# A change to a kernel

A Trainium2 kernel in raw Bass. Each change is traced through the code before it is run; then its result is given, and at the end why.

## The inputs

From the reference program:

~~~python
D_MODEL = 2048
BATCH = 1
SEQ = 1024
DEPTH = 1
DEC_BATCH = 8
DEC_SEQ = 16
PAST_LEN = 2048
CHUNK = 64
D_MIX = D_MODEL
D_GROUP = D_MIX // 4
ATT_HEADS = 8
ATT_DH = D_GROUP // ATT_HEADS
BAND = 8
REL_CLIP = 128
ML_HEADS = 4
ML_DH = D_GROUP // ML_HEADS
CONV_W = 3
S5_GROUP_CH = 16
S5_GROUPS = D_GROUP // S5_GROUP_CH
S5_STATE = 64
NORM_EPS = 1e-6
SPLITS = (D_GROUP,) * 4 + (D_GROUP,) * 5 + (2 * ML_HEADS,) + (D_GROUP,) * 4 + (D_GROUP,) * 2
D_IN = 15 * D_GROUP + 2 * ML_HEADS
kernel_name = "hybrid_streaming_encoder_step"
~~~

The reference program's inputs, by name, type and shape:

~~~text
x_prompt: float32 [1, 1024, 2048]
x_sample: float32 [8, 16, 2048]
cache_attn_k: float32 [1, 8, 512, 8, 64]
cache_attn_v: float32 [1, 8, 512, 8, 64]
state_mlstm_C: float32 [1, 8, 4, 128, 128]
state_mlstm_n: float32 [1, 8, 4, 128]
state_mlstm_m: float32 [1, 8, 4]
state_conv: float32 [1, 8, 2, 512]
state_s5_re: float32 [1, 8, 32, 64]
state_s5_im: float32 [1, 8, 32, 64]
norm_g: float32 [1, 2048]
w_in: float32 [1, 2048, 7688]
w_out: float32 [1, 2048, 2048]
attn_rel_bias: float32 [1, 8, 257]
mlstm_b_if: float32 [1, 8]
conv_w: float32 [1, 3, 512]
s5_A_re: float32 [1, 32, 64]
s5_A_im: float32 [1, 32, 64]
s5_log_dt: float32 [1, 32]
s5_B_re: float32 [1, 32, 64, 16]
s5_B_im: float32 [1, 32, 64, 16]
s5_C_re: float32 [1, 32, 16, 64]
s5_C_im: float32 [1, 32, 16, 64]
s5_D: float32 [1, 512]
s5_w_glu: float32 [1, 512, 512]
s5_b_glu: float32 [1, 512]
final_norm_g: float32 [2048]
~~~

## The kernel

This version passes the check below. Parts that the changes do not touch are left out, as marked.

~~~python
import concourse.bass as bass
from concourse import mybir
from contextlib import ExitStack
D = 2048
NP, NSTR, DT = 1024, 8, 16
NS = NSTR * DT
NT = NP + NS
TT = NT // 128
KT = D // 128
GC = NT // 3
BAND_KEYS = 640
SK = 512 + DT
LC = 8
NCP = NP // LC
NCS = NS // LC
NC = NCP + NCS
# ... lines 17 to 28 left out
def encoder_program(nc, x_all, x_t, w_in_t, w_gate, w_out_t, g_in, g_out, bias_p, bias_s, b_if, m_init,
# ... lines 30 to 39 left out
    ds = bass.ds
# ... lines 41 to 46 left out
    gS5 = dram("s5_gelu", [4, 128, LC * NC])
    kd = dram("s5_kernels", [8, 16, 15 * 16])
    top = ExitStack()
    with top:
        def sem(name):
            return top.enter_context(nc.semaphore(name))
        def sb(stack, name, shape, dt=F):
            return stack.enter_context(nc.sbuf_tensor(name, shape, dt))
# ... lines 55 to 75 left out
        ident = sb(top, "ident", [128, 128])
# ... lines 77 to 83 left out
        PW = sb(top, "PW", [128, 2, LC + 1, 16])
# ... lines 85 to 87 left out
        X = top.enter_context(nc.psum_tensor("X", [128, 5, 512], F))
# ... lines 89 to 142 left out
        st3 = ExitStack()
        kT = [sb(st3, "kT0", [128, 4, 512])]
        vc = sb(st3, "vc", [128, 4, 512])
        kT.append(sb(st3, "kT1", [128, 4, 512]))
        skn = sb(st3, "skn", [128, 4, DT])
        sbias = sb(st3, "sbias", [128, SK])
        sS = sb(st3, "sS", [128, SK])
        sPT = sb(st3, "sPT", [128, 512])
        sPN = sb(st3, "sPN", [DT, 128])
        sq = sb(st3, "sq", [128, 4, NS])
        sz = sb(st3, "sz", [128, 4, NS])
# ... lines 154 to 163 stand in the diff
        Kpad = sb(st4, "Kpad", [128, 2, 15 * 16])
        u8 = sb(st4, "u8", [128, 8, NC])
        Wc = sb(st4, "Wc", [128, 2, 4, LC + 1, 16])
        Vt = sb(st4, "Vt", [128, 2, 4, LC, 16])
        VT = sb(st4, "VT", [128, 2, 4, 128])
        Tz = sb(st4, "Tz", [128, 8, 128])
        T1 = sb(st4, "T1", [128, 8, NC])
        E5 = sb(st4, "E5", [128, 2, 4, NCP + 1])
        XS = sb(st4, "XS", [128, 2, 4, NC])
        BC = sb(st4, "BC", [128, 2, 2, 4, 16])
        w5 = sb(st4, "w5", [128, 4 * (LC + 1) * 16])
# ... lines 175 to 202 left out
        qm = sb(st5f, "qm", [128, NSTR * (128 + DT)])
# ... lines 204 to 220 left out
        cus = sb(st6c, "cus", [128, NSTR, DT + 2])
# ... lines 222 to 229 left out
        for kh in range(2):
# ... lines 231 to 233 left out
        for kh in range(2):
# ... lines 235 to 252 left out
        s_add = sem("s_add")
# ... lines 254 to 260 left out
        y_done = sem("y_done")
        ay_stored = sem("ay_stored")
        ss_in = sem("ss_in")
        kc_in, vc_in = sem("kc_in"), sem("vc_in")
        kq_done = sem("kq_done")
        vt_mm = sem("vt_mm")
        vt_ev = sem("vt_ev")
        vn_in = sem("vn_in")
        ss_mm = sem("ss_mm")
# ... lines 270 to 275 left out
        pt_ev = sem("pt_ev")
        so_mm = sem("so_mm")
        sy_done = sem("sy_done")
# ... lines 279 to 347 left out
        def gemm_segs(step, steps, tiles):
            cuts = steps if isinstance(steps, tuple) else [n * 6 * tiles // steps for n in range(steps + 1)]
            for s in range(cuts[step], cuts[step + 1]):
                yield s // 6, (s % 6) // 3, s % 3
# ... lines 352 to 374 left out
        def head_rows(a):
            return slice(64 * a, 64 * a + 64)
        def input_places(ri, st):
            if st < 3:
                return ((ri, NC * st, slice(0, NC)),)
            if ri == 0:
                return ((2, 0, slice(0, NC)),)
            return ((0, 3 * NC, slice(0, 64)), (1, 3 * NC, slice(64, NC)))
        def output_place(st, a):
            return X[:, (3 if st < 2 else 1) + a, NC * (st % 2):NC * (st % 2) + NC]
# ... lines 385 to 393 left out
        def conv_in(eng, e, own, f):
# ... lines 395 to 404 left out
            own(e.tensor_copy(cso[:, f], cus[:, :, DT:DT + 2]))
        def conv_taps(e, own, f):
            y = conv_y(f)
            outs = (y[:, 0:NP], rows_of_streams(y))
            for j in range(3):
                for o, x in zip(outs, (cub[:, j:j + NP], cus[:, :, j:j + DT])):
# ... lines 411 to 421 left out
        def _(sp):
# ... lines 423 to 425 left out
            def store_u(T, j, evacs=None):
                sp.wait_ge(evac_done, evacs or 3 * T + j + 4)
                if isinstance(T, int) and T <= T_SU(3, 0):
                    sp.dma_start(uT[T].rearrange("p (i n) -> p i n", i=LC)[:, :, GC // LC * j:GC // LC * (j + 1)],
                                 ev[:, j].rearrange("p (i n) -> p i n", i=LC)).then_inc(u_stored[j], 16)
                else:
                    sp.dma_start(uT[T, :, GC * j:GC * j + GC], ev[:, j]).then_inc(u_stored[j], 16)
            def gemm(T, kh, j, more=True, store=True):
                if j == 0 and more:
                    load_w(T + 1, kh)
                if kh == 1 and store:
                    store_u(T, j)
# ... lines 438 to 440 left out
            def gemms(base, step, steps, tiles, last=False):
                for t, kh, j in gemm_segs(step, steps, tiles):
                    gemm(base + t, kh, j, not (last and t == tiles - 1))
# ... lines 444 to 499 left out
            gemms(2, 0, 1, 3)
# ... lines 501 to 505 left out
            gemms(5, 0, 3, 3)
            gemms(5, 1, 3, 3)
            def load_pair(i):
                sp.wait_ge(s_mm, 8 * i + 1)
                stored(4 + 4 * i + 1)
                sp.dma_start(aq[:, :], uT[4 + 4 * i, :, 0:NP]).then_inc(qk_in, 16)
                sp.dma_start(ak[:, :], uT[5 + 4 * i, :, 0:NP]).then_inc(qk_in, 16)
                sp.wait_ge(s_add, 8 * i + 1)
                sp.dma_start(abias[:, :, :], bias_p[ds(2 * i, 2)].rearrange("h p n -> p h n")).then_inc(ab_in, 16)
                stored(4 + 4 * i + 2)
                sp.dma_start(av[:, :], uT[6 + 4 * i, :, 0:NP]).then_inc(v_in, 16)
            def load_keys(b, s):
                sp.wait_ge(s_mm, 33)
                sp.wait_ge(ss_mm, b)
                sp.dma_start(kT[s][:, :, :], k_cache_t[b]).then_inc(kc_in, 16)
            def attention(i, last):
                sp.wait_ge(ay_stored, 16 * i + 16)
                stored(4 + 4 * i + 3)
                sp.dma_start(az[:, :], uT[7 + 4 * i, :, 0:NP]).then_inc(z_in, 16)
                for g in range(8):
                    gemms(8 + 4 * i, g, 8, 4)
                    if g == 3 and last:
                        for n, dst in ((2, sv), (1, sk)):
                            sp.dma_start(dst[:, :, :], uT[T_ATT(0, n):T_ATT(3, n) + 1:4, :, NP:NT].rearrange("i p n -> p i n")).then_inc(ss_in, 16)
                    if g == 6 and not last:
                        sp.wait_ge(tp_mm, 9 * i + 2)
                        load_pair(i + 1)
                    if g == 6 and last:
                        load_keys(0, 0)
                sp.wait_ge(y_done, 8 * i + 9)
# ... lines 536 to 540 left out
            gemms(5, 2, 3, 3)
            with sp.Fori(0, 3) as i:
# ... lines 543 to 548 left out
            for n, dst in ((0, sq), (3, sz)):
                sp.dma_start(dst[:, :, :], uT[T_ATT(0, n):T_ATT(3, n) + 1:4, :, NP:NT].rearrange("i p n -> p i n")).then_inc(ab_in, 16)
            sp.dma_start(sbias[:, :], bias_s).then_inc(ab_in, 16)
            def load_new_values(b, s):
                sp.dma_start(vnew[s][:, :], vN[ds(b * DT, DT), :]).then_inc(vn_in, 16)
            sp.wait_ge(vt_ev, 1)
            sp.dma_start(vN, sv[:, :, :].rearrange("p h n -> p (h n)")).then_inc(vn_in, 16)
            sp.wait_ge(vn_in, 16)
            load_new_values(0, 0)
            def streams(i, last):
                for s in range(2):
                    b = 2 * i + s
                    sp.wait_ge(so_mm, 2 * b + 2)
                    sp.dma_start(vc[:, :, :], v_cache[b].rearrange("(t p) n -> p t n", p=128)).then_inc(vc_in, 16)
                    if not (last and s == 1):
                        sp.wait_ge(vn_in, 16 * b + 32)
                        load_new_values(b + 1, 1 - s)
                    if not (last and s == 1):
                        load_keys(b + 1, 1 - s)
                    sp.dma_start(kv_new[i, s], uT[5 + 4 * i + s, :, 512:NT]).then_inc(kv_out, 16)
                    gemms(24 + 2 * i, s, 2, 2)
            with sp.Fori(0, 3) as i:
                streams(i, False)
            streams(3, True)
            sp.wait_ge(sy_done, 9)
            for i in range(4):
                sp.dma_start(yT[i, :, NP:NT], sz[:, i]).then_inc(ay_stored, 16)
            sp.wait_ge(ay_stored, 144)
            sp.wait_ge(so_mm, 19)
            def load_u8(f):
                for t in range(LC):
                    sp.dma_start(u8[16 * t:16 * t + 16, :, :],
                                 uT[f].rearrange("(h c) (i n) -> i c h n", h=8, i=LC)[LC - 1 - t]).then_inc(u8_in, 16)
            def load_toeplitz(f):
                sp.wait_ge(k5_ev, f + 1)
                for st in range(4):
                    sp.dma_start(kd[2 * st:2 * st + 2].rearrange("a c n -> c a n"),
                                 Kpad[32 * st:32 * st + 16, :, :]).then_inc(kd_out, 16)
                sp.wait_ge(kd_out, 64 * f + 64)
                for t in range(LC):
                    sp.dma_start(Tz[16 * t:16 * t + 16, :, :],
                                 kd.rearrange("h c n -> c h n")[:, :, 16 * t:16 * t + 128]).then_inc(tz_in, 16)
            def store_gelu(f):
                for t in range(LC):
                    sp.dma_start(gS5[f].rearrange("(h c) (i n) -> i c h n", h=8, i=LC)[t],
                                 T1[16 * t:16 * t + 16, :, :]).then_inc(g5_stored, 16)
            def load_bc(f):
                sp.dma_start(BC[:, 0], s5_b[:, :, ds(4 * f, 4), :]).then_inc(bc_in, 16)
                sp.dma_start(BC[:, 1], s5_c[:, :, ds(4 * f, 4), :]).then_inc(bc_in, 16)
            def load_s0(f):
                sp.dma_start(s0[:, :, :, :], s5_s0[:, :, ds(4 * f, 4), :]).then_inc(s5_in, 16)
                sp.dma_start(dD[:, :, :], s5_d[:, f]).then_inc(s5_in, 16)
            def load_chunk(c, s):
                sp.wait_ge(my_done, c + 1)
                sp.dma_start(bc[:, s].rearrange("p k h n -> p (k h) n"),
                             rows[:, :, ds(c * 128, 128)].rearrange("k h n -> (k h) n").unsqueeze(0).broadcast_to([128, 8, 128])).then_inc(mq_in[s], 16)
                for n, heads in enumerate((uT[20:24], uT[24:31:2], uT[25:32:2])):
                    sp.dma_start(mqkv[:, s, n], heads[:, :, ds(c * 128, 128)].rearrange("h p n -> p h n")).then_inc(mq_in[s], 16)
            def s5(f, last):
                sp.wait_ge(t1_done, 3 * f + 3)
                load_u8(f)
                gemms(32 + 3 * f, 0, S5_CUTS[f], 3)
                gemms(32 + 3 * f, 1, S5_CUTS[f], 3)
                load_toeplitz(f)
                for n, (t, kh, j) in enumerate(gemm_segs(2, S5_CUTS[f], 3)):
# ... lines 614 to 616 left out
                    gemm(32 + 3 * f + t, kh, j)
                sp.wait_ge(xs_done, f + 2)
                sp.dma_start(s5_last[:, :, ds(4 * f, 4), :], FO[:, :, :, :]).then_inc(g5_stored, 16)
# ... lines 620 to 623 left out
                if last:
                    first, *others = gemm_segs(3, S5_CUTS[f], 3)
                    gemm(32 + 3 * f + first[0], first[1], first[2])
# ... lines 627 to 629 left out
                    for t, kh, j in others:
                        gemm(32 + 3 * f + t, kh, j)
                else:
                    gemms(32 + 3 * f, 3, S5_CUTS[f], 3)
# ... lines 634 to 637 left out
            def mlstm(i):
                for s in range(2):
                    c = 2 * i + s
                    sp.wait_ge(my_done, c + 2)
                    for n in range(2):
                        sp.dma_start(moz[:, n], uT[32 + n:42 + n:3, :, ds(c * 128, 128)].rearrange("h p n -> p h n")).then_inc(mo_in, 16)
                    load_chunk(c + 1, 1 - s)
                    for u in range(3):
                        gemms(44 + 2 * i, 3 * s + u, 6, 2)
                    sp.wait_ge(my_done, c + 3)
                    sp.dma_start(yT[4:8, :, ds(c * 128, 128)].rearrange("h p n -> p h n"), yb[:, :, :]).then_inc(my_stored, 16)
            with sp.Fori(0, 4) as i:
                mlstm(i)
            def pieces(a, b):
                for T, kh, j in tail_segs(a, b):
                    gemm(T, kh, j, T < NTILES - 1, T < T_CF(3, 0))
# ... lines 654 to 783 left out
        def _(pool):
            g = nc.gpsimd
            for s, n in ((w_split, 2), (half0_mm, 1), (bank_full, 3), (evac_done, 5), (gt_act, 1),
                         (u_stored[0], 16), (u_stored[1], 16), (u_stored[2], 16), (s_mm, 1), (s_add, 1),
                         (tp_mm, 1), (tp_evac, 1), (y_done, 1), (ay_stored, 16), (ss_mm, 1), (so_mm, 3), (sy_done, 1),
# ... lines 789 to 792 left out
            g.memset(ident[:, :], 0.0).then_inc(const_done, 1)
# ... lines 794 to 799 left out
            g.affine_select(out=ident[:, :], in_=ident[:, :], compare_op=ALU.not_equal, fill=1.0, base=0,
# ... lines 801 to 805 left out
            g.affine_select(out=bmask[:, :], in_=bmask[:, :], compare_op=ALU.is_ge, fill=0.0, base=0,
                            pattern=[[-DT, NSTR]], channel_multiplier=1).then_inc(const_done, 1)
# ... lines 808 to 810 left out
            g.affine_select(out=mask_s[:, :].rearrange("p (b t) -> p b t", t=DT),
                            in_=mask_s[:, :].rearrange("p (b t) -> p b t", t=DT), compare_op=ALU.is_ge, fill=NEG,
                            base=0, pattern=[[-DT, NSTR], [0, DT]], channel_multiplier=1).then_inc(const_done, 1)
            g.affine_select(out=bmask[:, :], in_=bmask[:, :], compare_op=ALU.is_ge, fill=0.0, base=DT - 1,
                            pattern=[[DT, NSTR]], channel_multiplier=-1).then_inc(const_done, 1)
# ... lines 816 to 834 left out
            with pool.Fori(3, NTILES) as T:
                split(T)
        @block.tensor
        def _(pe):
            mm = nc.tensor.matmul
            tr = nc.tensor.transpose
            def product(kk, j):
                kh, k = kk // 8, kk % 8
                hs = slice(GC * j, GC * j + GC)
                mm(G[:, j, 0:GC], whi[:, kh, k], hhi[:, kk, hs], start=(kk == 0), stop=False)
                mm(G[:, j, 0:GC], whi[:, kh, k], hlo[:, kk, hs], start=False, stop=False)
                return mm(G[:, j, 0:GC], wlo[:, kh, k], hhi[:, kk, hs], start=False, stop=(kk == 15))
            def gemm(T, kh, j):
                if j == 0:
                    pe.wait_ge(w_split, 2 * T + kh + 3)
                if kh == 0:
                    pe.wait_ge(evac_done, 3 * T + j + 1)
                for k in range(8):
                    last = product(8 * kh + k, j)
                if kh == 1:
                    last.then_inc(bank_full, 1)
                elif j == 2:
                    last.then_inc(half0_mm, 1)
            def gemms(base, step, steps, tiles):
                for t, kh, j in gemm_segs(step, steps, tiles):
                    gemm(base + t, kh, j)
            pe.wait_ge(const_done, 13)
            def spread_rstd(p):
                bank = (None, X[:, 3], X[:, 4], G[:, 1])[p]
                for i in range(3):
                    pe.wait_ge(diag_done, 3 * p + i - 1)
                    last = mm(bank[:, 128 * i:128 * i + 128], ones[:, :], diag[:, i], start=True, stop=True)
                last.then_inc(rb_mm, 1)
            def product1(kk, j):
                kh, k = kk // 8, kk % 8
                hs = slice(GC * j, GC * j + GC)
                mm(X[:, 2 + j, 0:GC], w1hi[:, kh, k], hhi[:, kk, hs], start=(kk == 0), stop=False)
                mm(X[:, 2 + j, 0:GC], w1hi[:, kh, k], hlo[:, kk, hs], start=False, stop=False)
                return mm(X[:, 2 + j, 0:GC], w1lo[:, kh, k], hhi[:, kk, hs], start=False, stop=(kk == 15))
            def gate_products(kk, j):
                gs_ = slice(GC * j, GC * j + GC)
                bank = X[0:16, min(j, 1), 0:GC]
                mm(bank, gx[:, kk], hhi[:, kk, gs_], start=(kk == 0), stop=False)
                return mm(bank, gx[:, kk], hlo[:, kk, gs_], start=False, stop=(kk == KT - 1))
# ... lines 879 to 905 left out
            for t, kh, j in gemm_segs(0, 1, 3):
# ... lines 907 to 909 left out
                gemm(2 + t, kh, j)
            pe.wait_ge(gt_act, GATE_R)
            for t in range(TT):
                last = tr(X[:, t // 5, 96 * (t % 5):96 * (t % 5) + 96], gR[0:96, 128 * t:128 * t + 128],
                          ident[0:96, 0:96])
            last.then_inc(gt_mm, 1)
            pe.wait_ge(gt_dve, GATE_DSEL)
            for t in range(TT):
                tr(X[:, 2, 64 + 4 * t:68 + 4 * t], gA[:, 128 * t:128 * t + 128], ident[0:4, 0:4])
            mm(X[:, 2, 0:64], ones4[:, :], dsel[:, :, :].rearrange("p a b -> p (a b)"), start=True, stop=True).then_inc(gt_mm, 1)
            gemms(5, 0, 1, 3)
            pe.wait_ge(gt_dve, GATE_END)
            def scores(i, g):
# ... lines 923 to 925 left out
                pe.wait_ge(s_add, 8 * i + g + 1)
                first = ak[:, 128 * k0:128 * k0 + min(n, 512)]
# ... lines 928 to 930 left out
                mm(X[:, 0, 0:m], q[0:64], first[0:64], start=True, stop=True)
                last = mm(X[:, 1, 0:m], q[64:128], first[64:128], start=True, stop=True)
                if nk == 5:
                    mm(X[:, 2, 0:128], q[0:64], rest[0:64], start=True, stop=True)
                    last = mm(X[:, 3, 0:128], q[64:128], rest[64:128], start=True, stop=True)
                last.then_inc(s_mm, 1)
            def attention(i, last_pair):
                pe.wait_ge(v_in, 16 * i + 16)
                pe.wait_ge(tp_evac, 9 * i + 1)
                pe.wait_ge(y_done, 8 * i + 1)
                for t in range(8):
                    last = tr(X[:, 3 + t // 4, 128 * (t % 4):128 * (t % 4) + 128], av[:, 128 * t:128 * t + 128], ident[:, :])
                last.then_inc(tp_mm, 1)
                for g in range(8):
                    k0, nk = band(g)
                    tg = list(gemm_segs(g, 8, 4))
# ... lines 947 to 950 left out
                    for t, kh, j in tg[:1]:
                        gemm(8 + 4 * i + t, kh, j)
                    pe.wait_ge(p_done, 8 * i + g + 1)
                    pe.wait_ge(tp_evac, 9 * i + g + 2)
                    pe.wait_ge(y_done, 8 * i + g + 1)
                    if 3 <= g < 7:
                        pe.wait_ge(s_add, 8 * i + g + 3)
                    for h in range(2):
                        for t in range(nk):
                            bk, c0 = pslot(h, t)
                            last = tr(X[:, bk, c0:c0 + 128], aS[:, g % 2, h, 128 * t:128 * t + 128], ident[:, :])
                    last.then_inc(tp_mm, 1)
                    for t, kh, j in tg[1:2]:
                        gemm(8 + 4 * i + t, kh, j)
                    for t, kh, j in tg[2:] if g < 7 else ():
                        gemm(8 + 4 * i + t, kh, j)
                    pe.wait_ge(tp_evac, 9 * i + g + 3)
                    for t in range(nk):
                        for h in range(2):
                            last = mm(X[64 * h:64 * h + 64, 4, 0:128], avn[:, k0 + t, 64 * h:64 * h + 64],
                                      aPT[:, BAND_KEYS * h + 128 * t:BAND_KEYS * h + 128 * t + 128], start=(t == 0), stop=(t == nk - 1))
                    last.then_inc(o_mm, 1)
                    for t, kh, j in tg[2:] if g == 7 else ():
                        gemm(8 + 4 * i + t, kh, j)
            scores(0, 0)
            with pe.Fori(0, 3) as i:
                attention(i, False)
            attention(3, True)
            pe.wait_ge(ss_in, 16)
            pe.wait_ge(y_done, 33)
# ... lines 981 to 1036 stand in the diff
                for ri in range(2):
                    for st in range(4):
                        for a in range(2):
                            last = mm(X[32 * st:32 * st + 32, 3 + a, 0:128], Bb[head_rows(a), ri, st],
                                      Wc[head_rows(a), ri, st, 0:LC].rearrange("p j c -> p (j c)"), start=(ri == 0), stop=(ri == 1))
                last.then_inc(k5_mm, 1)
                pe.wait_ge(ab_done, f + 1)
                for ri in range(2):
                    for st in range(4):
                        last = tr(X[:, ri, 128 * st:128 * st + 128], Vt[:, ri, st].rearrange("p t c -> p (t c)"), ident[:, :])
                    last.then_inc(vt5_mm, 1)
                gemms(32 + 3 * f, 1, S5_CUTS[f], 3)
                pe.wait_ge(vt5_ev, 2 * f + 2)
                pe.wait_ge(u8_in, 128 * f + 128)
                for ri in range(2):
                    for st in range(4):
                        for bank, c0, n in input_places(ri, st):
                            for a in range(2):
                                last = mm(X[head_rows(a), bank, c0:c0 + n.stop - n.start], VT[:, ri, st, head_rows(a)],
                                          u8[:, 2 * st + a, n], start=True, stop=True)
                last.then_inc(x5_mm, 1)
# ... lines 1058 to 1071 stand in the diff
                waits()
                for h in range(4):
                    last = tr(X[:, 3, 128 * h:128 * h + 128], qkv[2][:, h], ident[:, :])
                last.then_inc(vn_mm, 1)
                for h in range(4):
                    last = tr(X[:, 4, 128 * h:128 * h + 128], qkv[1][:, h], ident[:, :])
                last.then_inc(kn_mm, 1)
                for h in range(4):
                    last = mm(X[:, 0, 128 * h:128 * h + 128], qkv[1][:, h], qkv[0][:, h], start=True, stop=True)
                last.then_inc(st_mm, 1)
            with pe.Fori(0, 4) as i:
                for s in range(2):
# ... lines 1084 to 1090 left out
                    gemms(44 + 2 * i, 3 * s, 6, 2)
                    ml_front([mqkv[:, s, n] for n in range(3)], waits)
                    gemms(44 + 2 * i, 3 * s + 1, 6, 2)
# ... lines 1094 to 1096 left out
                    for h in range(4):
                        o = X[:, 2 + h // 2, 129 * (h % 2):129 * (h % 2) + 129]
                        mm(o, q2[:, h], CT[:, h], start=True, stop=False)
                        last = mm(o, WT[:, h], vn1[:, h], start=False, stop=True)
                    pe.wait_ge(wk_done, c + 1)
                    for h in range(4):
                        last = mm(X[:, 4 * (h // 2), 129 * (h % 2):129 * (h % 2) + 129], wsk[:, h], vn1[:, h],
                                  start=True, stop=True)
                    last.then_inc(u_mm, 1)
                    gemms(44 + 2 * i, 3 * s + 2, 6, 2)
                    pe.wait_ge(hn_done, c + 2)
                    for h in range(4):
                        last = tr(X[:, 1, 128 * h:128 * h + 128], hn[:, h], ident[:, :])
# ... lines 1110 to 1115 left out
            def pieces(a, b):
                for T, kh, j in tail_segs(a, b):
                    gemm(T, kh, j)
# ... lines 1119 to 1125 left out
            for h in range(4):
# ... lines 1127 to 1133 left out
                for b in (0, 2, 4, 6, 1, 3, 5, 7):
                    pair = slice(32 * (b // 2), 32 * (b // 2) + 32)
                    mm(o[pair], qm[:, 128 * b + 32 * (b // 2):128 * b + 32 * (b // 2) + 32], ct8[h % 2][:, b], start=(b % 2 == 0), stop=False)
                mm(o, WT[:, h], vn1[:, h], start=False, stop=True).then_inc(tp_done, 1)
# ... lines 1138 to 1140 left out
                mm(X[:, 4, 0:NSTR], wsk[:, h], wsm[:, h], start=True, stop=True).then_inc(cn_mm, 1)
                for r in range(4):
                    two = slice(32 * r, 32 * r + 32)
                    places = ((X[:, 2, 258:386], 0, 1), (X[:, 3, 258:386], 1, 2)) if r == 3 else ((pair_bank(r), 0, 2),)
                    for place, e0, e1 in places:
                        last = mm(place, vn1[two, h, 0:128], wkm[two, e0:e1].rearrange("p e k -> p (e k)"), start=True, stop=True)
# ... lines 1147 to 1151 left out
            for h in range(4):
                last = tr(X[:, 1, 128 * h:128 * h + 128], hn[:, h], ident[:, :])
# ... lines 1154 to 1157 left out
            for f in range(4):
                for j in range(3):
                    pe.wait_ge(sg_done, 3 * f + j + 1)
                    for k in range(4):
                        last = mm(X[:, j, 0:GC], wg[:, k, 128 * f:128 * f + 128], gl[:, k, GC * j:GC * j + GC],
# ... lines 1163 to 1168 left out
            with pe.Fori(0, 3) as t:
                for c in range(4):
                    for kh in range(2):
# ... lines 1172 to 1176 left out
                        for a in range(3):
# ... lines 1178 to 1180 left out
                            for k in range(8):
                                kk = 8 * kh + k
                                ysl = slice(128 * a, 128 * a + 128)
                                mm(o, yhi[kh][:, k, ysl], ohi[kh][:, k], start=(kk == 0), stop=False)
                                mm(o, ylo[kh][:, k, ysl], ohi[kh][:, k], start=False, stop=False)
                                last = mm(o, yhi[kh][:, k, ysl], olo[kh][:, k], start=False, stop=(kk == 15))
# ... lines 1187 to 1191 left out
        def _(act):
            fn = nc.scalar.activation
            def evac(T, kh, j, func, scale=1.0):
                if kh == 1:
                    act.wait_ge(bank_full, 3 * T + j + 4)
                    act.wait_ge(u_stored[j], 16 * T + 16)
                    fn(ev[:, j], G[:, j, 0:GC], func, scale=scale).then_inc(evac_done, 1)
            def evacs(base, step, steps, funcs):
                for t, kh, j in gemm_segs(step, steps, len(funcs)):
                    evac(base + t, kh, j, *funcs[t])
            COPY, SILU, SIGM = (ACT.Copy,), (ACT.Silu,), (ACT.Sigmoid,)
# ... lines 1203 to 1208 left out
            def spread_rstd(p):
                bank = (None, X[:, 3], X[:, 4], G[:, 1])[p]
                act.wait_ge(rb_mm, p)
                fn(Rb[p], bank[:, 0:GC], ACT.Copy).then_inc(hhi_done, 1)
            def copy_gates(j):
                act.wait_ge(gt_mm, j + 1)
                fn(gE[:, GC * j:GC * j + GC], X[0:16, 1, 0:GC], ACT.Copy).then_inc(gt_act, 1)
            def high_w0(kh):
                act.wait_ge(wraw[kh], 16)
                fn(whi[:, kh], wr[:, kh], ACT.Copy).then_inc(whi_done, 1)
            def high_w1(kh):
                act.wait_ge(wraw[kh], 32)
                fn(w1hi[:, kh], w1r[:, kh], ACT.Copy).then_inc(whi_done, 1)
            def evac_su_bank(T, j, bank, full):
                act.wait_ge(bank_full, full)
                act.wait_ge(u_stored[j], 16 * T + 16)
                fn(ev[:, j].rearrange("p (i n) -> p n i", i=LC), bank[:, 0:GC].rearrange("p (n i) -> p n i", i=LC),
                   ACT.Copy).then_inc(evac_done, 1)
# ... lines 1227 to 1229 left out
            def evac_tile(T, func):
                for kh in range(2):
                    for j in range(3):
                        evac(T, kh, j, func)
            act.wait_ge(const_done, 7)
            fn(stat[:, 2, 0:1], ident[:, 0:1], ACT.Sqrt)
            high_w0(0)
            for n in range(4 * KT):
# ... lines 1238 to 1242 left out
                fn(hhi[:, k, GC * j:GC * j + GC], x_lo[:, k, GC * j:GC * j + GC], ACT.Copy).then_inc(hhi_done, 1)
# ... lines 1244 to 1263 left out
                if n == 3 * KT + 6:
                    act.wait_ge(half0_mm, 3)
                    act.wait_ge(wraw[0], 48)
                    fn(whi[:, 0], wr[:, 0], ACT.Copy).then_inc(whi_done, 1)
# ... lines 1268 to 1272 left out
            fn(gB[:, :], gA[:, :], ACT.Exp, scale=-1.0).then_inc(gt_act, 1)
# ... lines 1274 to 1278 left out
            fn(gR[32:36, :], gM[:, :], ACT.Exp, scale=-1.0).then_inc(gt_act, 1)
# ... lines 1280 to 1286 left out
            fn(s5k[:, 0], sm[:, 1], ACT.Exp, scale=float(LC)).then_inc(s5a, 1)
            evac_tile(4, ACT.Copy)
# ... lines 1289 to 1301 left out
            def attention(i, last_pair):
                for src, dst in ((k_cache, k_shift), (v_cache, v_shift)):
                    act.dma_start(dst[ds(2 * i, 2)].rearrange("b r n -> r b n"),
                                  src[ds(2 * i, 2), DT:512, :].rearrange("b r n -> r b n")).then_inc(outs_done, 16)
                act.wait_ge(tp_mm, 9 * i + 2)
                fn(avn[:, :, :].rearrange("p a n -> p (a n)"), X[:, 3:5, :].rearrange("p a n -> p (a n)"), ACT.Copy).then_inc(tp_evac, 1)
                for g in range(8):
                    nk = band(g)[1]
                    T, kh = 8 + 4 * i + g // 2, g % 2
                    func = ACT.Silu if g // 2 == 3 and not last_pair else ACT.Copy
# ... lines 1312 to 1315 left out
                    evac(T, kh, 0, func)
                    act.wait_ge(tp_mm, 9 * i + g + 3)
                    pT = aPT[:, :].rearrange("p (h n) -> p h n", h=2)
                    m = 128 * min(nk, 4)
                    last = fn(pT[:, :, 0:m], X[:, 3:5, 0:m], ACT.Copy)
                    if nk == 5:
                        last = fn(pT[:, :, 512:640], X[:, 2, 0:256].rearrange("p (h n) -> p h n", h=2), ACT.Copy)
                    last.then_inc(tp_evac, 1)
                    evac(T, kh, 1, func)
                    evac(T, kh, 2, func)
            exps(0, 0)
            with act.Fori(0, 3) as i:
                attention(i, False)
# ... lines 1329 to 1348 stand in the diff
                    act.wait_ge(vt5_mm, 2 * f + ri + 1)
                    fn(VT[:, ri].rearrange("p s n -> p (s n)"), X[:, ri], ACT.Copy).then_inc(vt5_ev, 1)
                evacs(32 + 3 * f, 1, S5_CUTS[f], [SIGM, SILU, SILU])
                evacs(32 + 3 * f, 2, S5_CUTS[f], [SIGM, SILU, SILU])
                by_head = T1[:, :, :].rearrange("p (s a) n -> p s a n", a=2)
                act.wait_ge(y5_mm, f + 1)
                for a in range(2):
                    fn(by_head[:, 0:2, a], X[:, 3 + a, 0:2 * NC].rearrange("p (s n) -> p s n", s=2), ACT.Gelu_apprx_tanh).then_inc(t1_done, 1)
                fn(by_head[:, 2:4], X[:, 1:3, 0:2 * NC].rearrange("p a (s n) -> p s a n", s=2), ACT.Gelu_apprx_tanh).then_inc(t1_done, 1)
                evacs(32 + 3 * f, 3, S5_CUTS[f], [SIGM, SILU, SILU])
            with act.Fori(0, 4) as i:
                for s in range(2):
# ... lines 1361 to 1363 left out
                    fn(vn1[:, :, 0:128], X[:, 3].rearrange("p (h n) -> p h n", h=4), ACT.Copy).then_inc(vn_done, 1)
# ... lines 1365 to 1368 left out
            def pieces(a, b):
                for T, kh, j in tail_segs(a, b):
                    evac(T, kh, j, ACT.Copy)
            pieces(0, 1)
            act.wait_ge(vn_mm, 9)
            fn(vn1[:, :, 0:128], X[:, 3].rearrange("p (h n) -> p h n", h=4), ACT.Copy).then_inc(vn_done, 1)
# ... lines 1375 to 1390 left out
            def evac_conv(T, j, after):
                act.wait_ge(bank_full, 3 * T + j + 4)
                act.wait_ge(zero_done, after)
                fn(cv[:, 2, GC * j:GC * j + GC], G[:, j, 0:GC], ACT.Copy).then_inc(evac_done, 1)
            for j in range(3):
                evac_conv(T_CF(3, 0), j, conv_read(2))
            def high_y(t, ps):
                for p in ps:
# ... lines 1399 to 1403 left out
                    fn(ypart(yhi, p), yraw(p), ACT.Copy).then_inc(yhi_done, 1)
            def high_w(t, c, kh):
                for p in range(4 * kh, 4 * kh + 4):
# ... lines 1407 to 1411 left out
                    fn(ohi[kh][:, 2 * (p % 4):2 * (p % 4) + 2], orw[:, p % 4], ACT.Copy).then_inc(ohi_done, 1)
# ... lines 1413 to 1425 left out
            for t in range(3):
                for c in range(4):
# ... lines 1428 to 1431 left out
                    for a in range(3):
# ... lines 1433 to 1442 left out
                        elif c == 3:
                            act.wait_ge(ms_done, TT + 6 * t + 2 * a + 2)
                            act.wait_ge(oq_done, 34 + 2 * a)
                            fn(fst[:, a, 6:7], fst[:, a, 3:4], ACT.Sqrt, scale=1.0 / D, bias=fst[:, a, 5:6]).then_inc(rms_done, 1)
                            act.wait_ge(rstd_done, TT + 3 * t + a + 1)
                            own = LAST_COLUMNS[0]
                            fn(fo[:, a, own], fo[:, a, own], ACT.Copy, scale=fst[:, a, 7:8]).then_inc(oq_done, 1)
        @block.vector
        def _(dve):
# ... lines 1452 to 1460 left out
            def spread(t):
                rstd(t)
                dve.wait_ge(rstd_done, t + 1)
                tsc(diag[:, t % 3], ident[:, :], stat[:, 3, t:t + 1], None, MUL).then_inc(diag_done, 1)
# ... lines 1465 to 1470 left out
            def scaled_bank(T, bank):
                dve.wait_ge(bank_full, 4 + T)
                dve.wait_ge(u_stored[0], 16 * T + 16)
                by_step = lambda a: a[:, 0:GC].rearrange("p (n i) -> p n i", i=LC)
                tt(ev[:, 0].rearrange("p (i n) -> p n i", i=LC), by_step(bank), by_step(Rb[3]), MUL).then_inc(block0_scaled, 1)
# ... lines 1476 to 1532 left out
            g(v.memset(gK[:, NP:NT:DT], 0.0))
# ... lines 1534 to 1536 left out
            g(tt(gsm[:, 3, 8:16], gF[:, NP:NT:DT], gsm[:, 0, 8:16], ADD))
            g(tt(gsm[:, 4, 8:16], gsm[:, 3, 8:16], gI[:, NP:NT:DT], MAX))
            g(tt(gA[:, :], gI[:, :], gB[:, :], SUB))
            g(cp(gI[:, NP:NT:DT], gsm[:, 4, 8:16]))
            g(v.memset(gF[:, NP:NT:DT], NEG))
# ... lines 1542 to 1545 left out
            g(cp(gsm[:, 2, 8:16], gM[:, NP + DT - 1:NT:DT]))
            g(cp(gsm[:, 1, 0:8], gB[:, 127:NP:128]))
            g(cp(gsm[:, 1, 8:16], gB[:, NP + DT - 1:NT:DT]))
            g(tt(gB[:, :], gB[:, :], gM[:, :], SUB))
            assert g.count == GATE_ROWS, g.count
            def per_chunk(out, a, small):
                for sl, n, so in ((slice(0, NP), 128, slice(0, 8)), (slice(NP, NT), DT, slice(8, 16))):
# ... lines 1553 to 1580 left out
            c5(tsc(sm[:, 2], sm[:, 5], float(LC), None, MUL))
# ... lines 1582 to 1621 left out
            def add_max(i, g):
# ... lines 1623 to 1633 left out
                last.then_inc(s_add, 1)
                dve.wait_ge(s_add, 8 * i + g + 2)
# ... lines 1636 to 1644 left out
            def attention(i, last_pair):
                for g in range(8):
# ... lines 1647 to 1657 left out
                    tt(az[:, qs], X[:, 4, 0:128], az[:, qs], MUL).then_inc(y_done, 1)
            add_max(0, 0)
            normalise(0, 0)
            with dve.Fori(0, 3) as i:
                attention(i, False)
            attention(3, True)
            dve.wait_ge(ss_in, 32)
            v.memset(qblk[:, :, :], 0.0).then_inc(zero_done, 1)
            dve.wait_ge(zero_done, 1)
            def stream_operands(b):
                bs = ds(b * DT, DT)
# ... lines 1669 to 1678 stand in the diff
                    v.reduce_max(sst[:, 0:1], sS[:, :], AX, negate=True).then_inc(ss_max, 1)
                    dve.wait_ge(ss_e, b + 1)
                    v.reciprocal(sst[:, 2:3], sst[:, 1:2]).then_inc(ss_r, 1)
                    dve.wait_ge(ss_r, b + 1)
# ... lines 1683 to 1697 stand in the diff
            with dve.Fori(0, 4) as f:
                c5 = Chain(dve, s5c, S5_PREP + f * S5_STEPS)
                st4s = ds(4 * f, 4)
                dve.wait_ge(bc_in, 32 * f + 32)
                c5(tsc(BC[:, 1, 1], BC[:, 1, 1], -1.0, None, MUL))
                w = w5[:, 0:64].rearrange("p (s c) -> p s c", s=4)
                Bs = [Bb[:, n, :, 0:16] for n in range(2)]
                co_re, co_im = (s5k[:, n, st4s].unsqueeze(2).broadcast_to([128, 4, 16]) for n in (1, 2))
                c5(tt(Bs[0], BC[:, 0, 0], co_re, MUL))
                c5(tt(w, BC[:, 0, 1], co_im, MUL))
# ... lines 1708 to 1738 left out
                powers(Wc, LC + 1, [BC[:, 1, n] for n in range(2)], ADD, SUB).then_inc(ca_done, 1)
                dve.wait_ge(ca_done, f + 2)
                powers(Vt, LC, Bs, SUB, ADD).then_inc(ab_done, 1)
# ... lines 1742 to 1757 left out
                for n in range(2):
                    for st in range(4):
                        r8 = s5k[:, 0, ds(4 * f + st, 1)]
                        c5(v.tensor_tensor_scan(Vb[:, n, st], r8.broadcast_to([128, NCP]), Va[:, n, st], 0.0, MUL, ADD))
                after = XS[:, :, :, 1:NCP + 1]
                c5(v.memset(XS[:, :, :, 0:1], 0.0))
# ... lines 1764 to 1767 left out
                c5(cp(FO[:, :, :, 8], XS[:, :, :, NCP]))
                A8 = [PW[:, n:n + 1, LC, st4s].unsqueeze(3).broadcast_to([128, 2, 4, 8]) for n in range(2)]
                c5(cp(XS[:, :, :, NCP:NC:2], s0[:, :, :, :]))
                for step in range(2):
                    src = XS[:, :, :, NCP + step:NC:2]
# ... lines 1773 to 1776 left out
                    dst = XS[:, :, :, NCP + 1:NC:2] if step == 0 else FO[:, :, :, 0:8]
# ... lines 1778 to 1788 left out
            def ml_gates(c, s, mask):
                for h in range(4):
                    last = stt(EM[:, h], bc[:, s, 0, h], col[:, ds(c, 1), 2, h], mask[:, :], ADD, ADD)
# ... lines 1792 to 1800 left out
            def ml_norm(c, d2, h_out):
# ... lines 1802 to 1804 left out
                floor = col[:, ds(c, 1), 0].rearrange("p o (a h) -> p (o a) h", a=2)
# ... lines 1806 to 1812 left out
            with dve.Fori(0, 4) as i:
                for s in range(2):
# ... lines 1815 to 1819 left out
                    ml_mid(c,
                           lambda kx: tt(wsk[:, :, :], kx, col[:, ds(c, 1), 1].rearrange("p o h -> p (o h)").unsqueeze(2).broadcast_to([128, 4, 128]), MUL),
                           WT[:, :, :], EM[:, :, :])
                    dve.wait_ge(u_mm, c + 1)
                    for h in range(4):
                        last = stt(CT[:, h], CT[:, h], dec[:, h, ds(c, 1)],
# ... lines 1826 to 1847 left out
            def spread_head(h):
# ... lines 1849 to 1852 left out
                cp(qm[:, :].rearrange("p (b n) -> p b n", b=NSTR)[:, :, 0:DT],
# ... lines 1854 to 1856 left out
            for h in range(4):
# ... lines 1858 to 1864 left out
                first, third = (cnat[:, s, b:b + n].rearrange("p b k -> p (b k)") for b, n in ((0, 4), (4, 2)))
                tt(first.rearrange("p (a n) -> p a n", a=2), first.rearrange("p (a n) -> p a n", a=2), X[:, 0:2, 0:256], ADD)
# ... lines 1867 to 1877 left out
            def glu(f):
# ... lines 1879 to 1883 left out
                zn = z.rearrange("p (n i) -> p n i", i=LC)
                tt(zn, zn, gsg[:, :].rearrange("p (i n) -> p n i", i=LC), MUL).then_inc(gy_done, 1)
# ... lines 1886 to 1968 left out
S5_CUTS = ((0, 8, 10, 18, 18), (0, 4, 6, 15, 18), (0, 4, 6, 15, 18), (0, 4, 6, 15, 18))
# ... lines 1970 to 1974 left out
_OUTS = [("y_all", (NT, D)), ("kv_new", (4, 2, 128, 640)), ("k_shift", (NSTR, 512 - DT, 512)),
         ("v_shift", (NSTR, 512 - DT, 512)), ("c_prompt", (4, 128, 128)), ("n_prompt", (128, 4)),
# ... lines 1977 to 2051 left out
~~~

## The check

Each version is built for the chip and then run in the instruction-level simulator with its race detector on. The run must end, and the outputs must be finite and agree with the reference within bounds. A version can fail by a data race, a semaphore race, a deadlock, NaN or inf, wrong values, a read of memory that it has not written, or a refusal by the build. The simulator fills memory that was never written with NaN and refuses most reads of bytes that still belong to an earlier tile.

## Change 1, to the kernel above

~~~diff
--- before.py
+++ after.py
@@ -154,10 +154,10 @@
         qblk = sb(st3, "qblk", [128, 4, 32])
         vnew = [sb(st3, "vnew0", [DT, 512]), sb(st3, "vnew1", [DT, 512])]
         sst = sb(st3, "sst", [128, 4])
-        sb(st3, "rest_of_st2", [128, 212])
+        sO = sb(st3, "sO", [128, 128])
+        sb(st3, "rest_of_st2", [128, 84])
         sk = sb(st3, "sk", [128, 4, NS])
         sv = sb(st3, "sv", [128, 4, NS])
-        sO = sS[:, 0:128]
         st3.close()
         st4 = ExitStack()
         Bb = sb(st4, "Bb", [128, 2, 4, 32])
@@ -981,56 +981,60 @@
             for hp in range(4):
                 last = tr(X[:, 4, 128 * hp:128 * hp + 128], sv[:, hp], ident[:, :])
             last.then_inc(vt_mm, 1)
+            def stream_values(b, s):
+                pe.wait_ge(vc_in, 16 * b + 16)
+                pe.wait_ge(vt_ev, 1)
+                pe.wait_ge(vn_in, 16 * b + 32)
+                pe.wait_ge(pt_ev, 3 * b + 2)
+                for t in range(4):
+                    for hp in range(4):
+                        mm(X[32 * hp:32 * hp + 32, 4, 0:128], sPT[:, 128 * t + 32 * hp:128 * t + 32 * hp + 32],
+                           vc[:, t, 128 * hp:128 * hp + 128], start=(t == 0), stop=False)
+                for hp in range(4):
+                    last = mm(X[32 * hp:32 * hp + 32, 4, 0:128], sPN[:, 32 * hp:32 * hp + 32],
+                              vnew[s][:, 128 * hp:128 * hp + 128], start=False, stop=True)
+                last.then_inc(so_mm, 1)
             def turn_result(b):
                 pe.wait_ge(pt_ev, 3 * b + 3)
-                tr(X[:, 2, 0:128], sO, ident[:, :]).then_inc(so_mm, 1)
+                tr(X[:, 0, 0:128], sO[:, :], ident[:, :]).then_inc(so_mm, 1)
             def streams(i, first):
                 for s in range(2):
                     b = 2 * i + s
                     tg = list(gemm_segs(s, 2, 2))
-                    for t, kh, j in tg[:1]:
-                        gemm(24 + 2 * i + t, kh, j)
-                    pe.wait_ge(s_add, 33)
-                    pe.wait_ge(y_done, 33)
-                    for t, kh, j in tg[1:2]:
-                        gemm(24 + 2 * i + t, kh, j)
+                    if first and s == 0:
+                        gemm(24, tg[0][1], tg[0][2])
+                        pe.wait_ge(s_add, 33)
+                        pe.wait_ge(y_done, 33)
+                    else:
+                        stream_values(b - 1, 1 - s)
+                    if not first:
+                        pe.wait_ge(sy_done, b)
                     pe.wait_ge(kc_in, 16 * b + 16)
                     pe.wait_ge(kq_done, 3 * b + 3)
-                    if not (first and s == 0):
-                        turn_result(b - 1)
                     for hp in range(4):
                         mm(X2[32 * hp:32 * hp + 32, 0:512], qblk[:, hp], kT[s][:, hp, :], start=True, stop=True)
                     for hp in range(4):
                         last = mm(X2[32 * hp:32 * hp + 32, 512:SK], qblk[:, hp], skn[:, hp], start=True, stop=True)
                     last.then_inc(ss_mm, 1)
-                    for t, kh, j in tg[2:4]:
+                    for t, kh, j in tg[1 if first and s == 0 else 0:3]:
                         gemm(24 + 2 * i + t, kh, j)
                     pe.wait_ge(ss_p, b + 1)
                     for t in range(4):
                         tr(X[:, 2, 128 * t:128 * t + 128], sS[:, 128 * t:128 * t + 128], ident[:, :])
                     tr(X[0:DT, 3, 0:128], sS[:, 512:SK], ident[:, :]).then_inc(pt_mm, 1)
-                    pe.wait_ge(vc_in, 16 * b + 16)
-                    pe.wait_ge(vt_ev, 1)
-                    pe.wait_ge(vn_in, 16 * b + 32)
-                    for t, kh, j in tg[4:5]:
-                        gemm(24 + 2 * i + t, kh, j)
-                    pe.wait_ge(pt_ev, 3 * b + 2)
-                    for t in range(4):
-                        for hp in range(4):
-                            mm(X[32 * hp:32 * hp + 32, 4, 0:128], sPT[:, 128 * t + 32 * hp:128 * t + 32 * hp + 32],
-                               vc[:, t, 128 * hp:128 * hp + 128], start=(t == 0), stop=False)
-                    for hp in range(4):
-                        last = mm(X[32 * hp:32 * hp + 32, 4, 0:128], sPN[:, 32 * hp:32 * hp + 32],
-                                  vnew[s][:, 128 * hp:128 * hp + 128], start=False, stop=True)
-                    last.then_inc(so_mm, 1)
-                    for t, kh, j in tg[5:6]:
+                    if not (first and s == 0):
+                        turn_result(b - 1)
+                    for t, kh, j in tg[3:6]:
                         gemm(24 + 2 * i + t, kh, j)
             streams(0, True)
             with pe.Fori(1, 4) as i:
                 streams(i, False)
-            turn_result(7)
+            stream_values(7, 1)
             for f in range(4):
-                gemms(32 + 3 * f, 0, S5_CUTS[f], 3)
+                for n, (t, kh, j) in enumerate(gemm_segs(0, S5_CUTS[f], 3)):
+                    gemm(32 + 3 * f + t, kh, j)
+                    if f == 0 and n == 0:
+                        turn_result(7)
                 pe.wait_ge(sy_done, 9)
                 pe.wait_ge(t1_done, 3 * f + 3)
                 pe.wait_ge(ca_done, f + 2)
@@ -1058,14 +1062,14 @@
                 gemms(32 + 3 * f, 2, S5_CUTS[f], 3)
                 pe.wait_ge(xs_done, f + 2)
                 pe.wait_ge(tz_in, 128 * f + 128)
-                for group in ((0, 2), (1, 3)):
-                    for st in group:
+                for st in (0, 2, 1, 3):
+                    for a in range(2):
+                        mm(output_place(st, a), Tz[:, 2 * st + a], u8[:, 2 * st + a], start=(st % 2 == 0), stop=False)
+                for st in (0, 2, 1, 3):
+                    for ri in range(2):
                         for a in range(2):
-                            mm(output_place(st, a), Tz[:, 2 * st + a], u8[:, 2 * st + a], start=True, stop=False)
-                        for ri in range(2):
-                            for a in range(2):
-                                last = mm(output_place(st, a), Wc[head_rows(a), ri, st, 1:LC + 1].rearrange("p j c -> p (j c)"),
-                                          XS[head_rows(a), ri, st], start=False, stop=(ri == 1))
+                            last = mm(output_place(st, a), Wc[head_rows(a), ri, st, 1:LC + 1].rearrange("p j c -> p (j c)"),
+                                      XS[head_rows(a), ri, st], start=False, stop=(ri == 1))
                 last.then_inc(y5_mm, 1)
                 gemms(32 + 3 * f, 3, S5_CUTS[f], 3)
             def ml_front(qkv, waits):
@@ -1329,20 +1333,26 @@
             attention(3, True)
             act.wait_ge(vt_mm, 1)
             fn(sv[:, :, :].rearrange("p h n -> p (h n)"), X[:, 4], ACT.Copy).then_inc(vt_ev, 1)
-            with act.Fori(0, 4) as i:
+            def stream_result(b):
+                act.wait_ge(so_mm, 2 * b + 4)
+                fn(sO[:, :], X[:, 4, 0:128], ACT.Copy).then_inc(pt_ev, 1)
+            def streams(i, first):
                 for s in range(2):
                     b = 2 * i + s
+                    if not (first and s == 0):
+                        stream_result(b - 1)
                     act.wait_ge(ss_max, b + 1)
                     fn(sS[:, :], sS[:, :], ACT.Exp, bias=sst[:, 0:1], accum_out=sst[:, 1:2]).then_inc(ss_e, 1)
                     act.wait_ge(pt_mm, b + 1)
                     fn(sPT[:, :], X[:, 2], ACT.Copy).then_inc(pt_ev, 1)
                     fn(sPN[:, :], X[0:DT, 3, 0:128], ACT.Copy).then_inc(pt_ev, 1)
                     scale = (128 ** -0.5, 1.0)[s]
-                    evac(24 + 2 * i + s, 1, 0, ACT.Copy, scale)
-                    act.wait_ge(so_mm, 2 * b + 4)
-                    fn(sO, X[:, 4, 0:128], ACT.Copy).then_inc(pt_ev, 1)
-                    evac(24 + 2 * i + s, 1, 1, ACT.Copy, scale)
-                    evac(24 + 2 * i + s, 1, 2, ACT.Copy, scale)
+                    for j in range(3):
+                        evac(24 + 2 * i + s, 1, j, ACT.Copy, scale)
+            streams(0, True)
+            with act.Fori(1, 4) as i:
+                streams(i, False)
+            stream_result(7)
             for f in range(4):
                 evacs(32 + 3 * f, 0, S5_CUTS[f], [SIGM, SILU, SILU])
                 for ri in range(2):
@@ -1669,10 +1679,15 @@
                 cp(skn[:, :, :], sk[:, :, bs]).then_inc(kq_done, 1)
                 cp(qblk[0:64, :, 0:DT], sq[0:64, :, bs]).then_inc(kq_done, 1)
                 cp(qblk[64:128, :, DT:2 * DT], sq[64:128, :, bs]).then_inc(kq_done, 1)
-            def streams(i, last):
+            def stream_gate(b):
+                bs = ds(b * DT, DT)
+                dve.wait_ge(so_mm, 2 * b + 5)
+                o = X[:, 0, 0:128].rearrange("p (h n) -> p h n", h=4)
+                tt(sz[0:64, :, bs], o[0:64, :, 0:DT], sz[0:64, :, bs], MUL)
+                tt(sz[64:128, :, bs], o[64:128, :, DT:2 * DT], sz[64:128, :, bs], MUL).then_inc(sy_done, 1)
+            def streams(i, first, last):
                 for s in range(2):
                     b = 2 * i + s
-                    bs = ds(b * DT, DT)
                     dve.wait_ge(ss_mm, b + 2)
                     stt(sS[:, :], X2[:, 0:SK], 0.125, sbias[:, :], MUL, ADD).then_inc(ss_add, 1)
                     dve.wait_ge(ss_add, b + 1)
@@ -1683,15 +1698,15 @@
                     tsc(sS[:, :], sS[:, :], sst[:, 2:3], None, MUL).then_inc(ss_p, 1)
                     if not (last and s == 1):
                         stream_operands(b + 1)
-                    dve.wait_ge(so_mm, 2 * b + 5)
-                    o = X[:, 2, 0:128].rearrange("p (h n) -> p h n", h=4)
-                    tt(sz[0:64, :, bs], o[0:64, :, 0:DT], sz[0:64, :, bs], MUL)
-                    tt(sz[64:128, :, bs], o[64:128, :, DT:2 * DT], sz[64:128, :, bs], MUL).then_inc(sy_done, 1)
+                    if not (first and s == 0):
+                        stream_gate(b - 1)
             dve.wait_ge(ab_in, 112)
             stream_operands(0)
-            with dve.Fori(0, 3) as i:
-                streams(i, False)
-            streams(3, True)
+            streams(0, True, False)
+            with dve.Fori(1, 3) as i:
+                streams(i, False, False)
+            streams(3, False, True)
+            stream_gate(7)
             v.memset(Bb[:, :, :, :], 0.0)
             v.memset(Kpad[:, :, :], 0.0).then_inc(zero_done, 1)
             dve.wait_ge(zero_done, 2)
~~~

### Trace

1. The diff in order.
   - Buffers: `sO` gets its own 128 columns, and the padding drops from 212 to 84. It no longer aliases `sS`.
   - PE: `stream_values` is factored out and runs one trip late. `turn_result` writes bank 0 instead of bank 2. A `sy_done, b` wait is added, and the gemm slices are regrouped.
   - PE tail: `stream_values(7, 1)`, then `turn_result(7)` after the first segment of tile 32.
   - PE S5: all `Tz` products go before the `Wc` products, with `start=(st % 2 == 0)`.
   - ACT: `stream_result(b - 1)` opens trip b, with `stream_result(7)` after the loop.
   - DVE: `stream_gate(b - 1)` closes trip b and reads bank 0, with `stream_gate(7)` at the end.

2. Space for `sO`. 128 + 84 = 212, so `sk` and `sv` keep their addresses. Before `sO` lie 2048·3 + 64 + 528 + 528 + 512 + 128 + 512 + 512 + 128 + 1024 + 4 = 10084 columns. In `st4`, the printed tensors up to `BC` end at 256 + 480 + 1152·2 + 1024·3 + 1152 + 1032 + 1152 + 256 = 9704, so `w5` (576) covers `sO`. DVE writes `w5` after `stream_gate(7)`, which waits `so_mm` 19, the read of `sO`. The overlap is ordered. Any attention-era tenant of the old padding is in left-out lines.

3. Count of `so_mm`, which pool starts at 3. PE order is values(0) to 4, turn(0) to 5, values(1) to 6, and so on up to values(7) at 18 and turn(7) at 19. ACT waits `2 * b + 4`, which is values(b). DVE waits `2 * b + 5`, which is turn(b). SP waits `2 * b + 2` before loading `vc` for b, so for b=1 that is 4, values(0). The final `so_mm, 19` is met by turn(7). All counts agree.

4. Count of `pt_ev`. Trip 0 gives 2. Trip 1 gives 3 (`sO` of 0), 4, 5. Trip 2 gives 6, 7, 8. values(b) waits 3b+2 and turn(b) waits 3b+3, both by the right increment. After trip 7 the count is 23, and `stream_result(7)` makes 24, which turn(7) waits for.

5. Can the pipeline lock?
   - Trip b of PE needs `vc` b-1 and `kT` b, both loaded in SP trip b-1, and `vn_in` 16(b-1)+32, issued in SP trip b-2, or before the loop for b=1.
   - SP trip b needs values(b-1), which PE runs before scores(b).
   - SP's stores in trip b need gemms of tile 24+b. PE runs the last of those in its trip b after `ss_p`, and DVE gives that before waiting turn(b-1).
   - At the tail, turn(7) follows only segment 0 of tile 32, whose weights SP requested in its trip 7. SP's `sy_done, 9` is then met without later weights. No cycle appears.

6. Reuse of `sS`, `sPT`, `sO` and `vnew`.
   - DVE's `stt` of trip b+1 waits `ss_mm` b+3, later in PE order than the transposes of `sS` for b. The Trainium skill says matmuls start and complete in program order, so the reads are over.
   - ACT rewrites `sPT` in trip b after `so_mm` 2(b-1)+4, which means values(b-1) has read it.
   - `sO` for b is written after values(b), which follows turn(b-1).
   - `vnew[1-s]` is refilled after values(b-1).
   - `sst` is covered through the same `ss_mm` chain.

7. Banks 2, 3 and 4. values(b-1) has waited `pt_ev` 3(b-1)+2 before the transposes of b write banks 2 and 3, so ACT's copies are finished. values(b) into bank 4 waits `pt_ev` 3b+2, past the copy of `sO` for b-1 at 3b. values(0) waits `vt_ev`. These close.

8. Bank 0 in the loop. The definition of `X2` is left out. Banks 2, 3 and 4 are in use beside it, and the added `sy_done` wait fits `X2` spanning banks 0 and 1. Scores(b) write it, DVE's `stt` reads it, and turn(b-1) overwrites columns 0:128 after `ss_p, b + 1`, so the `stt` is done. Gate(b-1) then reads it. `sy_done` starts at 1 and gate(b) makes it b+2.
   - Trip 1: no earlier gate exists, and turn(0) follows.
   - Trip 2: `sy_done` 2 is gate(0), before scores(2) and turn(1).
   - Trip 7: `sy_done` 7 is gate(5), before scores(7) and turn(6).

   Each in-loop turn therefore has the previous gate behind it, because the trip's scores waited for it.

9. Bank 0 after the loop. What protects turn(7) from gate(6)? Gate(6) is issued by DVE at the end of trip 7, after `so_mm` 17 (turn(6)), and reads `X[:, 0, 0:128]`. Only its completion raises `sy_done` to 8.
   - After turn(6), PE runs `tg[3:6]`, `stream_values(7, 1)` (waits `vc_in` 128, `vt_ev`, `vn_in` 144, `pt_ev` 23), and `gemm(32, 0, 0)` (waits `w_split` 67, `evac_done` 97).
   - `turn_result(7)` then waits `pt_ev` 24.
   - `pt_ev` 24 comes from ACT, which waited `so_mm` 18, a PE increment. `evac_done` comes from ACT evacuations behind `bank_full` and `u_stored`. The `vc` load waits `so_mm` 16. The printed `split` loop runs on pool.
   - The last DVE increment PE observed is `ss_p` 8, issued before gate(6). With `last and s == 1` there is no `stream_operands(8)`, so `kq_done` adds nothing.

   Only `sy_done` ≥ 8 could carry gate(6). The next printed PE wait on it is `pe.wait_ge(sy_done, 9)`, placed after all the segment-0 gemms and thus after turn(7). SP's wait of 9 also needs turn(7) first. Hence PE's write of bank 0 and DVE's read of bank 0, all partitions and the same columns, have no order between them.

10. Is that distance in time an ordering? Several gemm segments and an ACT copy lie between, so values would usually survive. Distance is not a semaphore. The Trainium skill requires bank accesses by two engines to be guarded, and calls an overlap a hardware collision.

11. The S5 start flags. NC = 144. st 0 and 2 take columns 0:144 of banks 3+a and 1+a, and st 1 and 3 take columns 144:288 of the same banks. The `start` of st 0 clears the bits of the whole bank over all four quadrants. st 1 with `start=False` then finds clear bits at its own columns and overwrites. The later `Wc` products write 128 partitions, add everywhere, and no `start` comes after. This is the first of the two idioms the Trainium skill gives for groups sharing a bank, so the sums are right.

12. Operand legality. The transpose of `sO` [128,128] by `ident` into fp32 PSUM is fine. Each gate's `tt` has one PSUM input and one SBUF input. ACT reads PSUM and writes SBUF. Nothing here for the build to refuse.

13. Weighing. Counts, progress, space and accumulation hold. The one fault is at the drain of the pipeline: turn(7) overwrites bank 0 with only gate(5) known finished, while gate(6) may still read it. A detector that looks for ordering would flag it on any schedule. A left-out wait on `sy_done` 8 in another engine is the remaining doubt. The forecast is a data race on PSUM bank 0.

Verdict before the run: it fails with a data race (chance of passing: 13 in 100).

### Result

The version failed with a semaphore race.

~~~text
SemaphoreRace: SP (I-669) increments semaphore 149:kc_in from 32 to 48 and is not ordered after PE (I-5093)'s wait for it >= 32, which can be met by SP (I-581) (incremented it to 32) and also by this update: on hardware the wait may pass after either.
~~~

## Trying a fix

PE's wait for `kc_in` >= 32 is scores(1)'s `16 * b + 16`; SP's `load_keys(2, 0)` makes the update from 32 to 48. It waits only `so_mm` 4 and `ss_mm` 2, values(0) and scores(0), both before that PE wait, and never for keys(1) to land. Formerly `gemm(25, 0, 0)`, behind weights that SP requested after keys(1), preceded the wait; moving it behind the scores likely removed the cover. The repair must order each key load after the previous load's increments. A wait by SP before `load_keys(b + 1, 1 - s)` covers every trip, as its `vn_in` wait does. `turn_result(7)` lacks order too: step 9 shows it may overwrite bank 0 before gate(6), so it needs `sy_done` 8.

~~~diff
--- before.py
+++ after.py
@@ -565,4 +565,5 @@
                         load_new_values(b + 1, 1 - s)
                     if not (last and s == 1):
+                        sp.wait_ge(kc_in, 16 * b + 16)
                         load_keys(b + 1, 1 - s)
                     sp.dma_start(kv_new[i, s], uT[5 + 4 * i + s, :, 512:NT]).then_inc(kv_out, 16)
@@ -1035,4 +1036,5 @@
                     gemm(32 + 3 * f + t, kh, j)
                     if f == 0 and n == 0:
+                        pe.wait_ge(sy_done, 8)
                         turn_result(7)
                 pe.wait_ge(sy_done, 9)
~~~

SP sees all increments up to 16b+16 before it issues the load that adds the next 16, so no PE wait can be met by a later load. The keys awaited are already issued, so no cycle arises. Gate(6) waits only `so_mm` 17, given by turn(6), so the `sy_done` 8 wait also ends. The remaining risk is another order that the moved gemm segments carried, or an earlier tenant under `sO` in left-out lines. Chance of passing: 77 in 100.

The patched version stopped with an error in the simulator.

~~~text
RuntimeError: I-6269: start=False matmul into X outside an open accumulation group in that PSUM bank (none started, already stopped, or the data belongs to another group): missing start=True?
~~~

### A second try, on top of the first

Both order faults no longer show; an accumulation fault that they hid does. The message names a `start=False` matmul into `X` with no open group for its data. Among the edited products that is `output_place(1, a)` with `Wc`: `start=(st % 2 == 0)` opens a group in banks 3, 4, 1 and 2 for st 0 and 2, all writes of st 1 and 3 to columns 144:288 carry False, and the `Wc` products of st 0 have already stopped the group in banks 3 and 4 at `ri == 1` before those of st 1 come. Step 11 rested on cleared bits, but the check wants an accumulation group still open in the bank at each of these `start=False` matmuls. Giving st 1 a start while st 0 is open would clear st 0's bits. A repair that gives st 1 its own start must close a bank's first group before opening its second. Pairs (0, 2) and (1, 3) use four separate banks, so both `Tz` products can still precede `Wc` within each pair.

~~~diff
--- before.py
+++ after.py
@@ -1065,12 +1065,13 @@
                 pe.wait_ge(xs_done, f + 2)
                 pe.wait_ge(tz_in, 128 * f + 128)
-                for st in (0, 2, 1, 3):
-                    for a in range(2):
-                        mm(output_place(st, a), Tz[:, 2 * st + a], u8[:, 2 * st + a], start=(st % 2 == 0), stop=False)
-                for st in (0, 2, 1, 3):
-                    for ri in range(2):
+                for group in ((0, 2), (1, 3)):
+                    for st in group:
                         for a in range(2):
-                            last = mm(output_place(st, a), Wc[head_rows(a), ri, st, 1:LC + 1].rearrange("p j c -> p (j c)"),
-                                      XS[head_rows(a), ri, st], start=False, stop=(ri == 1))
+                            mm(output_place(st, a), Tz[:, 2 * st + a], u8[:, 2 * st + a], start=True, stop=False)
+                    for st in group:
+                        for ri in range(2):
+                            for a in range(2):
+                                last = mm(output_place(st, a), Wc[head_rows(a), ri, st, 1:LC + 1].rearrange("p j c -> p (j c)"),
+                                          XS[head_rows(a), ri, st], start=False, stop=(ri == 1))
                 last.then_inc(y5_mm, 1)
                 gemms(32 + 3 * f, 3, S5_CUTS[f], 3)
~~~

At most one group is open per bank: st 0 in banks 3 and 4, st 2 in banks 1 and 2, all stopped at `ri == 1` before st 1 and 3 start. A later start clears bits, not the finished sums. Operands, waits and the single `y5_mm` increment stay, so no count moves. The loop body serves all four values of f. What remains is a fault further on, or a race reported only after the run gets past this point. Chance of passing: 88 in 100.

The patched version passed the check.

The run confirms that the three hunks together pass; it was not on a chip. SP's `kc_in` wait and the grouping each cured their message. No run tested `sy_done` 8 alone. Two key loads no longer overlap, and the `Tz` products of st 1 and 3 follow the `Wc` products of st 0 and 2.

"waits only `so_mm` 4 and `ss_mm` 2" omits `vn_in` 48 and `s_mm` 33. "must order each key load after the previous load's increments": order after PE's wait also serves. "Both order faults no longer show": bank 0's had shown in no run. The cover by `gemm(25, 0, 0)` is a guess at left-out lines.

## Why change 1 failed

For a wait for at least a count, an uncounted increment is safe when it is ordered after the wait or after the increments that the wait counted; here the update from 32 to 48 was neither. The rule is the check's. The Trainium skill's DMA page says why a chip is exposed: two DMAs in flight on one semaphore can fill a count together, so scores(1) may read an unfinished `kT[1]`.

In the passing kernel values(0) came near the end of trip 0, and one segment of tile 24 and two of tile 25 came between it and the wait. The printed lines show no semaphore edge that protected it, so why it passed there is not pinned.

The second rule is also the check's: each of these `start=False` matmuls needs an accumulation group still open in that bank, and here the `Wc` products of st 0 had already stopped it at `ri == 1`. The skill's PSUM page is looser: with no start, a matmul overwrites where the bits are clear. In refusing this order the check is stricter than the chip rule that step 11 used. By that rule the refused order would give the same sums on a chip, so the last hunk satisfies the check and mends no wrong sum.

The trace in hindsight. Step 5 went wrong. It took `kT` only as something PE needs, asked whether the engines could lock, and never asked whether keys(b+1) could raise `kc_in` before PE's wait for keys(b). Step 3 counted only `so_mm`, and no step computed `sp.wait_ge(ss_mm, b)`. For b=2 it is 2, scores(0), while the wait for `kc_in` 32 guards scores(1). Both lines were printed. Moving values(0) directly before that wait made SP's release, `so_mm` 4, precede it immediately.

Step 9's race on bank 0 is a separate fault that fits the printed waits. The patched version closes it by `pe.wait_ge(sy_done, 8)`. No run reported that race, and none tested its wait alone, so step 13's "any schedule" claim has no run behind it.

Step 11's account of the bits agrees with the PSUM page, but the simulator refused the flags once the run got that far. The step asked whether the sums would be right and not whether the check accepts a `start=False` write outside an open group. Step 13 was thus wrong to call the bank 0 overlap "the one fault", and to say without limit that counts and accumulation hold: `kc_in` was never counted, and the check refuses the flags. Its forecast, a data race on PSUM bank 0, is not what the run reported.

To carry over. When a change moves the instruction that releases a prefetch, check for each DMA semaphore that load b+1 is issued only after the consumer's wait for load b, or after load b has landed, or that something ahead of the consumer's wait already covers load b, as `gemm(25, 0, 0)` likely did here. A wait that frees the buffer slot of load b-1 does not establish this. When a change drops a `start`, check also that the simulator still has a group open in that bank, not already stopped by an earlier product there, at each `start=False` matmul that follows.
